# A change to a kernel

A Trainium2 kernel in Tile for eight cores. Each change is traced through the code before it is run; then its result is given, and at the end why.

## The inputs

From the reference program:

~~~python
D_MODEL = 2048
BATCH = 1
SEQ = 512
DEPTH = 2
N_META = 16
N_MIXERS = 2
EPS = 1e-6
A_INNER = 2 * D_MODEL
A_HEADS = 8
A_HEAD_IN = A_INNER // A_HEADS
A_DV = A_HEAD_IN
A_DQK = A_HEAD_IN // 2
A_CONV = 4
A_CHUNK = 64
B_HEAD_DIM = 128
B_HEADS = D_MODEL // B_HEAD_DIM
B_INNER = B_HEADS * B_HEAD_DIM
B_QBLOCK = 128
N_A = (DEPTH + 1) // 2
N_B = DEPTH // 2
kernel_name = 'hybrid_mlstm_fox_meta'
_drawn_inputs = setup_float32
def setup_float32(seed: int = 0) -> dict:
    key = jax.random.key(0)
    ks = jax.random.split(key, 24)
    nrm = jax.random.normal
    f32 = jnp.float32
    x = nrm(ks[0], (BATCH, SEQ, D_MODEL), f32)
    meta_tokens = nrm(ks[1], (N_META, D_MODEL), f32)
    a_norm = 1.0 + 0.02 * nrm(ks[2], (N_A, D_MODEL), f32)
    a_w_in = nrm(ks[3], (N_A, D_MODEL, 3 * A_INNER), f32) * D_MODEL ** -0.5
    a_conv_w = nrm(ks[4], (N_A, A_CONV, A_INNER), f32) * A_CONV ** -0.5
    a_conv_b = 0.02 * nrm(ks[5], (N_A, A_INNER), f32)
    a_w_q = nrm(ks[6], (N_A, A_HEADS, A_HEAD_IN, A_DQK), f32) * A_HEAD_IN ** -0.5
    a_w_k = nrm(ks[7], (N_A, A_HEADS, A_HEAD_IN, A_DQK), f32) * A_HEAD_IN ** -0.5
    a_w_v = nrm(ks[8], (N_A, A_HEADS, A_HEAD_IN, A_DV), f32) * A_HEAD_IN ** -0.5
    gate_in = 2 * A_HEADS * A_DQK + A_HEADS * A_DV
    a_w_gate = nrm(ks[9], (N_A, gate_in, 2 * A_HEADS), f32) * gate_in ** -0.5
    b_in = 0.1 * nrm(ks[10], (N_A, A_HEADS), f32)
    b_fg = jnp.linspace(3.0, 6.0, A_HEADS, dtype=f32)[None, :] + 0.1 * nrm(ks[11], (N_A, A_HEADS), f32)
    a_b_gate = jnp.concatenate([b_in, b_fg], axis=-1)
    a_head_norm = 1.0 + 0.02 * nrm(ks[12], (N_A, A_INNER), f32)
    a_skip = 1.0 + 0.02 * nrm(ks[13], (N_A, A_INNER), f32)
    a_w_out = nrm(ks[14], (N_A, A_INNER, D_MODEL), f32) * A_INNER ** -0.5
    b_norm = 1.0 + 0.02 * nrm(ks[15], (N_B, D_MODEL), f32)
    b_w_in = nrm(ks[16], (N_B, D_MODEL, 4 * B_INNER + B_HEADS), f32) * D_MODEL ** -0.5
    b_b_f = 3.0 + 0.5 * nrm(ks[17], (N_B, B_HEADS), f32)
    b_q_norm = 1.0 + 0.02 * nrm(ks[18], (N_B, B_HEAD_DIM), f32)
    b_k_norm = 1.0 + 0.02 * nrm(ks[19], (N_B, B_HEAD_DIM), f32)
    b_w_out = nrm(ks[20], (N_B, B_INNER, D_MODEL), f32) * B_INNER ** -0.5
    final_norm = 1.0 + 0.02 * nrm(ks[21], (D_MODEL,), f32)
    return {'x': x, 'meta_tokens': meta_tokens,
            'a_norm': a_norm, 'a_w_in': a_w_in, 'a_conv_w': a_conv_w, 'a_conv_b': a_conv_b,
            'a_w_q': a_w_q, 'a_w_k': a_w_k, 'a_w_v': a_w_v, 'a_w_gate': a_w_gate, 'a_b_gate': a_b_gate,
            'a_head_norm': a_head_norm, 'a_skip': a_skip, 'a_w_out': a_w_out,
            'b_norm': b_norm, 'b_w_in': b_w_in, 'b_b_f': b_b_f, 'b_q_norm': b_q_norm,
            'b_k_norm': b_k_norm, 'b_w_out': b_w_out, 'final_norm': final_norm}
def setup_float32(seed=0):
    import zlib
    import numpy as np
    out = dict(_drawn_inputs(seed))
    spreads = {}
    factors = {'a_conv_b': 3.274,
     'a_head_norm': 5.773,
     'a_skip': 8.0,
     'b_norm': 8.0,
     'b_q_norm': 8.0,
     'b_k_norm': 8.0,
     'final_norm': 2.764}
    for name, (base, spread) in spreads.items():
        noise = np.random.default_rng([zlib.crc32(name.encode()), seed]).standard_normal(out[name].shape)
        drawn = base * np.exp(spread * noise) if base else spread * noise
        out[name] = __import__('jax').numpy.asarray(drawn.astype(out[name].dtype))
    for name, factor in factors.items():
        out[name] = (out[name] * factor).astype(out[name].dtype)
    return out
def setup_inputs():
    return {k: jnp.asarray(v).astype(jnp.bfloat16) for k, v in setup_float32(0).items()}
~~~

## The kernel

This version passes the check below. Parts that the changes do not touch are left out, as marked.

~~~python
import math
from concourse import bass, mybir
F32 = mybir.dt.float32
BF = mybir.dt.bfloat16
FH = mybir.dt.float16
ACT = mybir.ActivationFunctionType
ALU = mybir.AluOpType
GROUPS = [list(range(8))]
CORES = ("core_a", "core_b", "hbm")
N_META = 16
EPS = 1e-6
BIG = 1e30
T0 = [0, 272]
NT = [272, 256]
SG = [[(0, 128), (128, 128), (256, 16)], [(0, 128), (128, 128)]]
NP = [384, 256]
def input_shard_spec():
    return {
        "a_norm": (None, CORES),
        "a_conv_w": (None, None, CORES),
        "a_conv_b": (None, CORES),
        "a_w_q": (None, CORES, None, None),
        "a_w_k": (None, CORES, None, None),
        "a_w_v": (None, CORES, None, None),
        "a_head_norm": (None, CORES),
        "a_skip": (None, CORES),
        "a_w_out": (None, None, CORES),
        "b_norm": (None, CORES),
        "b_w_out": (None, None, CORES),
        "final_norm": (CORES,),
        "b_b_f": (None, CORES),
    }
def kernel(tc, ins, outs):
    nc = tc.nc
    pid = nc.sync.partition_id()
    x = ins["x"]
    meta = ins["meta_tokens"]
    out = outs[0]
    with (
        tc.sbuf_pool(name="cst", bufs=1) as cp,
        tc.sbuf_pool(name="wgt", bufs=1) as wp,
        tc.sbuf_pool(name="act", bufs=1) as ap,
        tc.sbuf_pool(name="tmp", bufs=2) as tp,
        tc.psum_pool(name="pmm", bufs=4) as pmm,
        tc.psum_pool(name="ptr", bufs=2) as ptr,
        tc.psum_pool(name="psc", bufs=2) as psc,
    ):
        V, S, G, PE, SP = nc.vector, nc.scalar, nc.gpsimd, nc.tensor, nc.sync
        def t272():
            return tp.tile([128, 272], F32, name="s272", bufs=4)
        def t2():
            return tp.tile([128, 2, 272], F32, name="t2", bufs=3)
        def mm_bank():
            return pmm.tile([128, 512], F32, name="mm")
        def sm_bank():
            return ptr.tile([128, 512], F32, name="tr")
        S.preload_act_table_set("natural_log_exp_and_others")
        xs = wp.tile([128, 5, 256], BF, name="xs")
        cs = bass.ds(pid * 256, 256)
        S.dma_start(out=xs[0:16, 0, :], in_=meta[:, bass.ds(S.partition_id() * 256, 256)])
        SP.dma_start(out=xs[16:128, 0, :], in_=x[0, 0:112, cs])
        SP.dma_start(out=xs[:, 1, :], in_=x[0, 112:240, cs])
        SP.dma_start(out=xs[0:16, 2, :], in_=x[0, 240:256, cs])
        SP.dma_start(out=xs[:, 3:5, :], in_=x[0, 256:512, cs].rearrange("(g p) f -> p g f", p=128))
        id_f = cp.tile([128, 128], F32, name="id_f")
        G.memset(id_f[:], 1.0)
        G.affine_select(out=id_f[:], in_=id_f[:], compare_op=ALU.is_equal, fill=0.0, base=0, pattern=[[-1, 128]], channel_multiplier=1)
        id_b = cp.tile([128, 128], BF, name="id_b")
        V.tensor_copy(id_b[:], id_f[:])
        small = cp.tile([128, 64], BF, name="small")
        smallf = cp.tile([128, 64], F32, name="smallf")
# ... lines 72 to 76 left out
        b_f = smallf[:, 48:50]
        g_a = smallf[:, 50:52]
        qkw = cp.tile([128, 1], F32, name="qkw")
        def load_cols(q, dst, src):
            q.dma_start(out=dst, in_=src.rearrange("(n p) -> p n", p=128), allow_slow_non_contiguous=True)
        load_cols(S, small[:, 50:52], ins["a_norm"][0, :])
        V.tensor_copy(g_a, small[:, 50:52])
        def load_small():
            for j in range(4):
                load_cols(G, small[:, 16 + 4 * j:20 + 4 * j], ins["a_conv_w"][0, j, :])
            load_cols(G, small[:, 32:36], ins["a_conv_b"][0, :])
            load_cols(G, small[:, 36:40], ins["a_head_norm"][0, :])
            load_cols(G, small[:, 40:44], ins["a_skip"][0, :])
            load_cols(G, small[:, 44:46], ins["b_norm"][0, :])
            load_cols(G, small[:, 46:47], ins["b_q_norm"][0, :])
            load_cols(G, small[:, 47:48], ins["b_k_norm"][0, :])
            G.dma_start(out=small[:, 48:50], in_=ins["b_b_f"][0, :].partition_broadcast(128), allow_slow_non_contiguous=True)
        def use_small():
            V.tensor_copy(smallf[:, 16:36], small[:, 16:36])
        def use_small2():
            V.tensor_copy(smallf[:, 36:50], small[:, 36:50])
            V.scalar_tensor_tensor(qkw[:], smallf[:, 46:47], float(128 ** -0.5), smallf[:, 47:48], op0=ALU.mult, op1=ALU.mult)
        def wtile(name, k, f, tag=None):
            return wp.tile([128, k, f], BF, name=name, tag=tag or name)
        epsc = cp.tile([128, 1], F32, name="epsc")
        V.memset(epsc[:], EPS)
        lneps = cp.tile([128, 1], F32, name="lneps")
        V.memset(lneps[:], math.log(EPS))
        onec = cp.tile([128, 1], F32, name="onec")
        V.memset(onec[:], 1.0)
        ones_f = cp.tile([128, 288], F32, name="ones_f")
        V.memset(ones_f[:], 1.0)
        ones_b = cp.tile([128, 128], BF, name="ones_b")
        V.memset(ones_b[:], 1.0)
        mask_st = cp.tile([128, 128], F32, name="mask_st")
        G.memset(mask_st[:], 0.0)
        G.affine_select(out=mask_st[:], in_=mask_st[:], compare_op=ALU.is_ge, fill=BIG, base=0, pattern=[[1, 128]], channel_multiplier=-1)
        mask_ts = cp.tile([128, 128], F32, name="mask_ts")
        G.memset(mask_ts[:], 0.0)
        G.affine_select(out=mask_ts[:], in_=mask_ts[:], compare_op=ALU.is_ge, fill=BIG, base=0, pattern=[[-1, 128]], channel_multiplier=1)
        sel2 = cp.tile([16, 2, 128], F32, name="sel2")
        sel2c = cp.tile([16, 2], F32, name="sel2c")
        V.tensor_reduce(sel2c[:], id_f[0:16, 0:16].rearrange("p (r a) -> p a r", a=2), axis=mybir.AxisListType.X, op=ALU.add)
        sel3 = cp.tile([24, 3, 128], F32, name="sel3")
        sel3c = cp.tile([24, 3], F32, name="sel3c")
        V.tensor_reduce(sel3c[:], id_f[0:24, 0:24].rearrange("p (r a) -> p a r", a=3), axis=mybir.AxisListType.X, op=ALU.add)
        for a in range(2):
            V.tensor_scalar(sel2[:, a, :], ones_f[0:16, 0:128], sel2c[:, a:a + 1], None, op0=ALU.mult)
        for a in range(3):
            V.tensor_scalar(sel3[:, a, :], ones_f[0:24, 0:128], sel3c[:, a:a + 1], None, op0=ALU.mult)
        ss24 = cp.tile([128, 8, 3], BF, name="ss24")
        V.memset(ss24[:], 0.0)
        V.memset(ss24[:, :, 2:3], 1.0)
        win = ins["a_w_in"][0]
        wA = [wtile(f"wA{i}", 16, 512, tag=f"T{i}") for i in range(3)]
        def load_wA(i):
            for c in range(4):
                SP.dma_start(
                    out=wA[i][:, 4 * c:4 * c + 4, :],
                    in_=win[512 * c:512 * c + 512, bass.ds(pid * 512 + 4096 * i, 512)].rearrange("(k p) f -> p k f", p=128),
                )
        load_wA(0)
        load_small()
        load_wA(1)
        load_wA(2)
        wq = wtile("wq", 4, 256)
        wk = wtile("wk", 4, 256)
        wv = wtile("wv", 4, 512)
        for t, n in ((wq, "a_w_q"), (wk, "a_w_k"), (wv, "a_w_v")):
            SP.dma_start(out=t[:], in_=ins[n][0, 0].rearrange("(k p) f -> p k f", p=128))
        gwr = wp.tile([128, 8, 16], BF, name="gwr")
        wg = ins["a_w_gate"][0]
        SP.dma_start(out=gwr[:, 0:2, :], in_=wg[bass.ds(pid * 256, 256), :].rearrange("(k p) f -> p k f", p=128))
        SP.dma_start(out=gwr[:, 2:4, :], in_=wg[bass.ds(pid * 256 + 2048, 256), :].rearrange("(k p) f -> p k f", p=128))
        SP.dma_start(out=gwr[:, 4:8, :], in_=wg[bass.ds(pid * 512 + 4096, 512), :].rearrange("(k p) f -> p k f", p=128))
        bgb = cp.tile([128, 2], BF, name="bgb")
        SP.dma_start(
            out=bgb[:],
            in_=ins["a_b_gate"][0, :].rearrange("(a s) -> s a", a=2)[bass.ds(pid, 1), :].rearrange("s a -> (s a)").partition_broadcast(128),
            allow_slow_non_contiguous=True,
        )
        wo = wtile("wo", 32, 256, tag="T4")
        for c in range(2):
            SP.dma_start(out=wo[:, 16 * c:16 * c + 16, :], in_=ins["a_w_out"][0, 2048 * c:2048 * c + 2048, :].rearrange("(k p) f -> p k f", p=128))
        wbi = ins["b_w_in"][0]
        wfr = wp.tile([128, 2, 16], BF, name="wfr")
        SP.dma_start(out=wfr[:], in_=wbi[bass.ds(pid * 256, 256), 6144:6160].rearrange("(k p) f -> p k f", p=128))
        wf24 = wp.tile([128, 2, 8, 3], BF, name="wf24")
        V.memset(wf24[:], 0.0)
        fng = wp.tile([128, 256], BF, name="fng")
        G.dma_start(out=fng[:], in_=ins["final_norm"][:].partition_broadcast(128))
        wBt = [None, None]
        def load_wB(which):
            wBt[which] = wtile(f"wB{which}", 16, 512, tag=("T0", "T3")[which])
            for i, off in enumerate(((0, 2048), (4096, 6160))[which]):
                SP.dma_start(out=wBt[which][:, :, 256 * i:256 * i + 256], in_=wbi[:, bass.ds(pid * 256 + off, 256)].rearrange("(k p) f -> p k f", p=128))
        def wBs(w, k, a0, n):
            return wBt[w // 2][:, k, 256 * (w % 2) + a0:256 * (w % 2) + a0 + n]
        load_wB(1)
        bg = cp.tile([128, 2], F32, name="bg")
        gw = wp.tile([128, 8, 16], FH, name="gw")
        gwv = wp.tile([128, 4, 16], BF, name="gwv")
        def prep_gate():
            V.tensor_copy(
                gw[:, 0:4, :].rearrange("p k (s a) -> p k s a", a=2),
                gwr[:, 0:4, :].rearrange("p k (a s) -> p k s a", a=2),
            )
            V.tensor_copy(
                gwv[:].rearrange("p k (s a) -> p k s a", a=2),
                gwr[:, 4:8, :].rearrange("p k (a s) -> p k s a", a=2),
            )
            V.tensor_copy(bg[:], bgb[:])
            V.tensor_copy(wf24[:, :, :, 0:2], wfr[:].rearrange("p k (s a) -> p k s a", a=2))
        def fold_gate_v():
            wvT = ap.tile([128, 4, 512], BF, name="wvT", tag="u")
            for dt in range(4):
                ps = ptr.tile([128, 1024], BF, name="tr")
                for et in range(4):
                    PE.transpose(ps[:, et * 128:et * 128 + 128], wv[:, et, dt * 128:dt * 128 + 128], id_b[:])
                V.tensor_copy(wvT[:, dt, :], ps[:, 0:512])
            ps = sm_bank()
            for et in range(4):
                for dt in range(4):
                    PE.matmul(ps[:, et * 16:et * 16 + 16], wvT[:, dt, et * 128:et * 128 + 128], gwv[:, dt, :], start=dt == 0, stop=dt == 3)
            V.tensor_copy(gw[:, 4:8, :].rearrange("p k f -> p (k f)"), ps[:, 0:64])
        def rsqrt_ip(dst, src, scale=1.0, bias=None):
            S.activation(dst, src, ACT.Ln, bias=bias if bias is not None else 0.0, scale=scale)
            S.activation(dst, dst, ACT.Exp, scale=-0.5)
        def sigmoid_from(dst, tmp, src_f32):
            S.activation(tmp, src_f32, ACT.Exp, scale=-1.0)
            S.activation(tmp, tmp, ACT.Ln, bias=onec[:])
            S.activation(dst, tmp, ACT.Exp, scale=-1.0)
        def logsig(dst, src, bias_ap, n):
            t = t272()
            S.activation(t[:, 0:n], src, ACT.Abs, bias=bias_ap)
            S.activation(t[:, 0:n], t[:, 0:n], ACT.Exp, scale=-1.0)
            S.activation(t[:, 0:n], t[:, 0:n], ACT.Ln, bias=onec[:])
            V.tensor_scalar(dst, src, bias_ap, 0.0, op0=ALU.add, op1=ALU.min)
            V.tensor_tensor(dst, dst, t[:, 0:n], op=ALU.subtract)
        def diag_cols(dst, src, n):
            for i in range(n):
                scr = tp.tile([128, 128], F32, name="dg", bufs=3)
                V.tensor_tensor_reduce(out=scr[:], in0=src[:, 128 * i:128 * i + 128], in1=id_f[:], scale=1.0, scalar=0.0,
                                       op0=ALU.mult, op1=ALU.add, accum_out=dst[:, i:i + 1])
        xT = [None, None]
        xm, qT, kT, vA, acol, xc = [None] * 2, [None] * 2, [None] * 2, [None] * 2, [None] * 2, [None] * 2
        Bc, Mc, em, yg, so, sz = [None] * 2, [None] * 2, [None] * 2, [None] * 2, [None] * 2, [None] * 2
        tg = [[0, 1, 2], [3, 4]]
        xt_rows = [128, 128, 16, 128, 128]
        rs_bc = ap.tile([128, 528], F32, name="rs_bc")
        stx = ap.tile([128, 5], F32, name="stx")
        stxg = ap.tile([128, 8, 5], F32, name="stxg")
        def a_xT(h):
            N = NT[h]
            xo = ap.tile([128, 2, 272], FH, name="xo", tag=("yA", "u")[h])
            for j in range(2):
                ps = ptr.tile([128, 1024], BF, name="tr")
                o = 0
                for g in tg[h]:
                    r = xt_rows[g]
                    PE.transpose(ps[:, o:o + r], xs[0:r, g, j * 128:j * 128 + 128], id_b[0:r, 0:r])
                    o += r
                if j == 0:
                    V.tensor_scalar(xo[:, j, 0:N], ps[:, 0:N], g_a[:, j:j + 1], None, op0=ALU.mult)
                else:
                    S.activation(xo[:, j, 0:N], ps[:, 0:N], ACT.Copy, scale=g_a[:, j:j + 1])
            xT[h] = ap.tile([128, 16, N], FH, name="xT", tag=f"xT{h}")
            with tc.collective(replica_groups=GROUPS, shared_outs=[xT[h][:]], sems=1) as cc:
                inc = cc.remote_dma_broadcast_einops(xT[h][:], xo[:, :, 0:N], remote_sem=cc.sems[0], repeat="R p t f -> S p (R t) f")
                cc.wait_inc(cc.sems[0], inc, acquire=[xT[h][:]])
        def a_stats():
            V.memset(stx[:], 1.0)
            for g in range(5):
                r = xt_rows[g]
                scr = tp.tile([128, 256], BF, name="b272", bufs=5)
                S.activation(scr[0:r, :], xs[0:r, g, :], ACT.Square, accum_out=stx[0:r, g:g + 1])
            with tc.collective(replica_groups=GROUPS, shared_outs=[stxg[:]], sems=1) as cc:
                inc = cc.remote_dma_broadcast_einops(stxg[:], stx[:], remote_sem=cc.sems[0], repeat="R p f -> S p R f")
                cc.wait_inc(cc.sems[0], inc, acquire=[stxg[:]])
        def a_rstd():
            ssq = tp.tile([128, 5], F32, name="ssq")
            V.tensor_reduce(ssq[:], stxg[:].rearrange("p r g -> p g r"), axis=mybir.AxisListType.X, op=ALU.add)
            rsqrt_ip(ssq[:], ssq[:], scale=1.0 / 2048, bias=epsc[:])
            for h in range(2):
                ps = sm_bank()
                o = 0
                for g in tg[h]:
                    r = xt_rows[g]
                    dg = tp.tile([128, 128], F32, name="dg", bufs=3)
                    V.tensor_scalar(dg[0:r, 0:r], id_f[0:r, 0:r], ssq[0:r, g:g + 1], None, op0=ALU.mult)
                    PE.matmul(ps[:, o:o + r], ones_f[0:r, 0:128], dg[0:r, 0:r], start=True, stop=True)
                    o += r
                S.copy(rs_bc[:, T0[h]:T0[h] + NT[h]], ps[:, 0:NT[h]])
        def rs(h):
            return rs_bc[:, T0[h]:T0[h] + NT[h]]
        def a_xm_init(h):
            N, P = NT[h], NP[h]
            xm[h] = ap.tile([128, 4, 3 + 384], FH, name=f"xm{h}")
            if h == 0:
                V.memset(xm[h][:, :, 0:3], 0.0)
                V.memset(xm[h][:, :, 3 + N:3 + P], 0.0)
            xc[h] = ap.tile([128, 4, 272], FH, name=f"xc{h}")
            kT[h] = ap.tile([128, 2, 384], FH, name=f"kT{h}")
            qT[h] = ap.tile([128, 2, 272], FH, name=f"qT{h}")
            if P > N:
                V.memset(kT[h][:, :, N:P], 0.0)
            vA[h] = ap.tile([128, len(SG[h]), 512], FH, name=f"vA{h}")
            so[h] = ap.tile([128, 4, 272], FH, name=f"so{h}")
            if h == 0:
                sz[h] = ap.tile([128, 4, 272], FH, name=f"sz{h}", tag="sz")
        def a_xm0_mm():
            banks = [mm_bank() for _ in range(4)]
            for k in range(16):
                for f in range(4):
                    PE.matmul(banks[f][:, 0:272], wA[0][:, k, f * 128:f * 128 + 128], xT[0][:, k, 0:272], start=k == 0, stop=k == 15)
            return banks
        def a_xm0_evac(banks):
            for f in range(4):
                V.tensor_tensor(xm[0][:, f, 3:3 + 272], banks[f][:, 0:272], rs(0), op=ALU.mult)
            V.tensor_copy(xm[1][:, :, 0:3], xm[0][:, :, 272:275])
        def a_xm_f(h, f):
            N = NT[h]
            ps = mm_bank()
            for k in range(16):
                PE.matmul(ps[:, 0:N], wA[0][:, k, f * 128:f * 128 + 128], xT[h][:, k, 0:N], start=k == 0, stop=k == 15)
            V.tensor_tensor(xm[h][:, f, 3:3 + N], ps[:, 0:N], rs(h), op=ALU.mult)
        def a_conv2(h, fp):
            N = NT[h]
            c = t2()[:, :, 0:N]
            for i in range(2):
                f = 2 * fp + i
                V.tensor_scalar(c[:, i, :], xm[h][:, f, 3:3 + N], cw[3][:, f:f + 1], cb[:, f:f + 1], op0=ALU.mult, op1=ALU.add)
                for j in (2, 1, 0):
                    V.scalar_tensor_tensor(c[:, i, :], xm[h][:, f, j:j + N], cw[j][:, f:f + 1], c[:, i, :], op0=ALU.mult, op1=ALU.add)
            sg = t2()[:, :, 0:N]
            sigmoid_from(sg, sg, c)
            V.tensor_tensor(xc[h][:, 2 * fp:2 * fp + 2, 0:N], sg, c, op=ALU.mult)
        def a_oz2(h, which, fp):
            N = NT[h]
            pr = t2()[:, :, 0:N]
            for i in range(2):
                f = 2 * fp + i
                ps = mm_bank()
                for k in range(16):
                    PE.matmul(ps[:, 0:N], wA[which][:, k, f * 128:f * 128 + 128], xT[h][:, k, 0:N], start=k == 0, stop=k == 15)
                V.tensor_tensor(pr[:, i, :], ps[:, 0:N], rs(h), op=ALU.mult)
            if h == 1 and which == 2 and fp == 0:
                sz[1] = ap.tile([128, 4, 272], FH, name="sz1", tag="sz")
            d = (so if which == 1 else sz)[h][:, 2 * fp:2 * fp + 2, 0:N]
            if which == 1:
                sigmoid_from(d, pr, pr)
            else:
                sg = t2()[:, :, 0:N]
                sigmoid_from(sg, sg, pr)
                V.tensor_tensor(d, sg, pr, op=ALU.mult)
        def a_qk(h):
            N = NT[h]
            for w_, dst in ((wq, qT[h]), (wk, kT[h])):
                for d in range(2):
                    ps = mm_bank()
                    for e in range(4):
                        PE.matmul(ps[:, 0:N], w_[:, e, d * 128:d * 128 + 128], xc[h][:, e, 0:N], start=e == 0, stop=e == 3)
                    S.copy(dst[:, d, 0:N], ps[:, 0:N])
        gr = [None] * 2
        def a_gates_send(h):
            N = NT[h]
# ... lines 343 to 347 left out
            gs = ap.tile([16, 272], F32, name="gs", tag="den")
            V.tensor_copy(gs[:, 0:N], ps[0:16, 0:N])
            gr[h] = ap.tile([16, 272], F32, name=f"gr{h}")
            with tc.collective(replica_groups=GROUPS, shared_outs=[gr[h][:, 0:N]], sems=1) as cc:
                inc = cc.remote_dma_broadcast_einops(gr[h][:, 0:N], gs[:, 0:N], remote_sem=cc.sems[0], rearrange="R (S a) f -> S (R a) f")
                cc.wait_inc(cc.sems[0], inc, acquire=[gr[h][:, 0:N]])
        def a_v1(h, i):
            ps = mm_bank()
            for e in range(4):
                PE.matmul(ps[:, :], xm[h][:, e, 3 + 128 * i:3 + 128 * i + 128], wv[:, e, :], start=e == 0, stop=e == 3)
            S.copy(vA[h][:, i, :], ps[:, :])
        def a_gates_recv(h):
            N, P = NT[h], NP[h]
            ig = ap.tile([128, 384], F32, name="ig")
# ... lines 362 to 366 left out
            Bc[h] = ap.tile([128, 272], F32, name=f"Bc{h}")
            Mc[h] = ap.tile([128, 272], F32, name=f"Mc{h}")
# ... lines 369 to 373 left out
            acol[h] = ap.tile([128, 4], F32, name=f"acol{h}")
            diag_cols(acol[h], ig, len(SG[h]))
        def mix_groups(h):
            g = []
            for hh in range(h + 1):
                for i, (s0, sn) in enumerate(SG[hh]):
                    g.append((hh, i, s0, 0 if hh < h else s0, hh == h))
            return g
        wts = [None] * 2
        def a_scores(h, gi):
            N = NT[h]
            if gi == 0:
                wts[h] = ap.tile([128, 5, 272], FH, name="wt")
# ... lines 387 to 390 left out
            D = t272()
            lo = tl
            if diag:
                wd = min(128, N - tl)
                mk = tp.tile([128, 128], F32, name="dg", bufs=3)
# ... lines 396 to 402 left out
        def a_num(h):
            N = NT[h]
            glist = mix_groups(h)
            wt = wts[h]
            em_ = ap.tile([128, 272], F32, name="em")
# ... lines 408 to 410 left out
            u = ap.tile([128, 4, 272], F32, name="u")
            us[h] = u
            sq = [tp.tile([128, 272], BF, name="b272", bufs=5) for _ in range(4)]
# ... lines 414 to 422 left out
            den = ap.tile([128, 272], F32, name="den")
# ... lines 424 to 426 left out
        def a_fin(h):
            N = NT[h]
# ... lines 429 to 433 left out
            r = ap.tile([128, 272], F32, name="rn", tag="em")
            V.scalar_tensor_tensor(r[:, 0:N], pss[:, 0:N], 1.0 / 512, den[:, 0:N], op0=ALU.mult, op1=ALU.add)
            rsqrt_ip(r[:, 0:N], r[:, 0:N])
            y = ap.tile([128, 4, 272], FH, name="y", tag="yA")
            for dt in range(4):
                sx = tp.tile([128, 272], FH, name="b272", bufs=5)
# ... lines 440 to 443 left out
            yg[h] = ap.tile([128, 32, N], FH, name="yg", tag="yg")
            with tc.collective(replica_groups=GROUPS, shared_outs=[yg[h][:]], sems=1) as cc:
                inc = cc.remote_dma_broadcast_einops(yg[h][:], y[:, :, 0:N], remote_sem=cc.sems[0], repeat="R p t f -> S p (R t) f")
                cc.wait_inc(cc.sems[0], inc, acquire=[yg[h][:]])
        hg, hTs, aux, hws, hss = [None] * 2, [None] * 2, [None] * 2, [None] * 2, [None] * 2
        def a_out(h, j):
            N = NT[h]
            if j == 0:
                hTs[h] = ap.tile([128, 2, N], BF, name=f"hT{h}")
                hws[h] = ap.tile([128, 2, N], FH, name="hw")
                hss[h] = ap.tile([128, 2, N], BF, name="hs")
            hT, hw, hs = hTs[h], hws[h], hss[h]
            ps = mm_bank()
            o = 0
            for g in tg[h]:
                r = xt_rows[g]
                PE.matmul(ps[:, o:o + r], xs[0:r, g, j * 128:j * 128 + 128], id_b[0:r, 0:r], start=o == 0, stop=False, skip_group_check=True)
                o += r
            for k in range(32):
                PE.matmul(ps[:, 0:N], wo[:, k, j * 128:j * 128 + 128], yg[h][:, k, :], start=False, stop=k == 31, skip_group_check=True)
            V.tensor_scalar(hw[:, j, :], ps[:, 0:N], g_b[:, j:j + 1], None, op0=ALU.mult)
            S.activation(hs[:, j, :], ps[:, 0:N], ACT.Square)
            S.copy(hT[:, j, :], ps[:, 0:N])
        def a_out_send(h):
            N = NT[h]
            hw, hs = hws[h], hss[h]
            ps = sm_bank()
            for j in range(2):
                PE.matmul(ps[0:24, 0:N], wf24[:, j].rearrange("p s a -> p (s a)"), hw[:, j, :], start=j == 0, stop=False)
            for j in range(2):
                PE.matmul(ps[0:24, 0:N], ss24[:].rearrange("p s a -> p (s a)"), hs[:, j, :], start=False, stop=j == 1)
            ax = ap.tile([24, N], F32, name="ax", tag="den")
            V.tensor_copy(ax[:], ps[0:24, 0:N])
            hg[h] = ap.tile([128, 16, N], FH, name=f"hg{h}", tag=f"xT{h}")
            aux[h] = ap.tile([24, N], F32, name=f"aux{h}", tag=f"gr{h}")
            with tc.collective(replica_groups=GROUPS, shared_outs=[hg[h][:], aux[h][:]], sems=2) as cc:
                i1 = cc.remote_dma_broadcast_einops(hg[h][:], hw[:], remote_sem=cc.sems[1], repeat="R p t f -> S p (R t) f")
                i0 = cc.remote_dma_broadcast_einops(aux[h][:], ax[:], remote_sem=cc.sems[0], rearrange="R (S a) f -> S (R a) f")
                cc.wait_inc(cc.sems[1], i1, acquire=[hg[h][:]])
                cc.wait_inc(cc.sems[0], i0, acquire=[aux[h][:]])
        kB, vB, qB, zB, r2c = [None] * 2, [None] * 2, [None] * 2, [None] * 2, [None] * 2
        msbs, r2s = [None] * 2, [None] * 2
        def b_aux(h):
            N = NT[h]
            msb = ap.tile([128, 272], F32, name="msb", tag=f"Mc{h}")
            msbs[h] = msb
            ps = sm_bank()
            PE.matmul(ps[:, 0:N], sel3[:, 2, :], aux[h][:], start=True, stop=True)
            V.tensor_scalar(msb[:, 0:N], ps[:, 0:N], 1.0 / 2048, EPS, op0=ALU.mult, op1=ALU.add)
            r2 = ap.tile([128, 384], F32, name="r2", tag="ig")
            r2s[h] = r2
            rsqrt_ip(r2[:, 0:N], msb[:, 0:N])
            V.tensor_scalar(msb[:, 0:N], msb[:, 0:N], EPS, None, op0=ALU.mult)
            if NP[h] > N:
                V.memset(r2[:, N:NP[h]], 1.0)
            r2c[h] = ap.tile([128, 4], F32, name=f"r2c{h}")
            diag_cols(r2c[h], r2, len(SG[h]))
            qB[h] = ap.tile([128, 2, 256], FH, name=f"qB{h}", tag=f"qT{h}")
            kB[h] = ap.tile([128, 2, 272], FH, name=f"kB{h}", tag=f"kT{h}")
            vB[h] = ap.tile([128, len(SG[h]), 256], BF, name=f"vB{h}", tag=f"xm{h}")
            zB[h] = ap.tile([128, 2, 256], BF, name=f"zB{h}", tag=f"so{h}")
        def b_c(h):
            N = NT[h]
            for a in range(2):
                ps = sm_bank()
                PE.matmul(ps[:, 0:N], sel3[:, a, :], aux[h][:], start=True, stop=True)
                fx = t272()
                V.tensor_tensor(fx[:, 0:N], ps[:, 0:N], r2s[h][:, 0:N], op=ALU.mult)
                lf = t272()
                logsig(lf[:, 0:N], fx[:, 0:N], b_f[:, a:a + 1], N)
                V.tensor_tensor_scan(cfull[a][:, T0[h]:T0[h] + N], ones_f[:, 0:N], lf[:, 0:N],
                                     0.0 if h == 0 else cfull[a][:, 271:272], op0=ALU.mult, op1=ALU.add)
        def b_qk(h, which):
            N = NT[h]
            q0 = N - 256
            o, n = (0, N) if which == 1 else (q0, 256)
            pss, sqs = [], []
            for a in range(2):
                ps = mm_bank()
                for k in range(16):
                    PE.matmul(ps[:, 0:n], wBs(which, k, a * 128, 128), hg[h][:, k, o:o + n], start=k == 0, stop=k == 15)
                sq = tp.tile([128, 272], BF, name="b272", bufs=5)
                S.activation(sq[:, 0:n], ps[:, 0:n], ACT.Square)
                pss.append(ps)
                sqs.append(sq)
            return pss, sqs
        def b_qkn(h, which, st_):
            N = NT[h]
# ... lines 532 to 540 left out
            for a in range(2):
                if which == 1:
                    V.scalar_tensor_tensor(kB[h][:, a, 0:n], pss[a][:, 0:n], qkw[:], r[:, a, :], op0=ALU.mult, op1=ALU.mult)
                else:
                    V.tensor_tensor(qB[h][:, a, :], pss[a][:, 0:n], r[:, a, :], op=ALU.mult)
        def b_v(h):
            for i, (s0, sn) in enumerate(SG[h]):
                ps = mm_bank()
                for k in range(16):
                    PE.matmul(ps[0:sn, 0:256], hg[h][:, k, s0:s0 + sn], wBs(2, k, 0, 256), start=k == 0, stop=k == 15)
                S.activation(vB[h][0:sn, i, :], ps[0:sn, 0:256], ACT.Copy, scale=r2c[h][0:sn, i:i + 1])
        def b_z(h):
            N = NT[h]
            q0 = N - 256
            pr = t2()[:, :, 0:256]
            for a in range(2):
                ps = mm_bank()
                for k in range(16):
                    PE.matmul(ps[:, 0:256], wBs(3, k, a * 128, 128), hg[h][:, k, q0:N], start=k == 0, stop=k == 15)
                V.tensor_tensor(pr[:, a, :], ps[:, 0:256], r2s[h][:, q0:N], op=ALU.mult)
            sg = t2()[:, :, 0:256]
            sigmoid_from(sg, sg, pr)
            V.tensor_tensor(zB[h][:, :, :], sg, pr, op=ALU.mult)
        yT, yq, yqh, Pms = {}, {}, {}, {}
        def b_attn_s(b, a):
            h, qi = b // 2, b % 2
            tb = N_META + 128 * b
            ns = tb + 128
            lhs = qB[h][:, a, 128 * qi:128 * qi + 128]
            ps = psc.tile([128, 512], F32, name="sc")
            two = ns > 512
            pd = mm_bank()[:, 0:128] if two else ps[:, tb:ns]
            mx = tp.tile([128, 8], F32, name="mx", bufs=4)
            cd = tp.tile([128, 128], F32, name="dg", bufs=3)
            V.tensor_tensor(cd[:], cfull[a][:, tb:ns], mask_ts[:], op=ALU.add)
            segs = []
            for lo, hi, dst, d0 in ((0, tb, ps, 0), (tb, ns, pd, tb)):
                for hh in range(2):
                    c0, c1 = max(lo, T0[hh]), min(hi, T0[hh] + NT[hh])
                    if c0 < c1:
                        segs.append((hh, c0, c1, dst, d0))
            for hh, c0, c1, dst, d0 in segs:
                PE.matmul(dst[:, c0 - d0:c1 - d0], lhs, kB[hh][:, a, c0 - T0[hh]:c1 - T0[hh]], start=True, stop=True, skip_group_check=True)
            V.tensor_tensor_reduce(out=ps[:, 0:tb], in0=ps[:, 0:tb], in1=cfull[a][:, 0:tb], scale=1.0, scalar=-3e38,
                                   op0=ALU.subtract, op1=ALU.max, accum_out=mx[:, 4:5])
            V.tensor_tensor_reduce(out=pd, in0=pd, in1=cd[:], scale=1.0, scalar=mx[:, 4:5],
                                   op0=ALU.subtract, op1=ALU.max, accum_out=mx[:, 0:1])
            V.tensor_scalar(mx[:, 1:2], mx[:, 0:1], -1.0, None, op0=ALU.mult)
            Pm = tp.tile([128, 528], BF, name="Pm", bufs=3)
            if two:
                S.activation(Pm[:, 0:tb], ps[:, 0:tb], ACT.Exp, bias=mx[:, 1:2], accum_out=mx[:, 5:6])
                S.activation(Pm[:, tb:ns], pd, ACT.Exp, bias=mx[:, 1:2], accum_out=mx[:, 6:7])
                V.tensor_tensor(mx[:, 2:3], mx[:, 5:6], mx[:, 6:7], op=ALU.add)
            else:
                S.activation(Pm[:, 0:ns], ps[:, 0:ns], ACT.Exp, bias=mx[:, 1:2], accum_out=mx[:, 2:3])
            V.reciprocal(mx[:, 3:4], mx[:, 2:3])
            V.tensor_scalar(Pm[:, 0:ns], Pm[:, 0:ns], mx[:, 3:4], None, op0=ALU.mult)
            Pms[b, a] = Pm
        def b_attn_v(b, a):
            h, qi = b // 2, b % 2
            ns = N_META + 128 * b + 128
            Pm = Pms[b, a]
            grp = []
            for hh in range(h + 1):
                for i, (s0, sn) in enumerate(SG[hh]):
                    g0 = T0[hh] + s0
                    if g0 < ns:
                        grp.append((hh, i, g0, min(sn, ns - g0)))
            pt = ptr.tile([128, 1024], BF, name="tr")
            pT = tp.tile([128, 5, 128], BF, name="pT")
            for gi, (hh, i, g0, sn) in enumerate(grp):
                PE.transpose(pt[0:sn, gi * 128:gi * 128 + 128], Pm[:, g0:g0 + sn], id_b[:])
            for gi, (hh, i, g0, sn) in enumerate(grp):
                (V.tensor_copy if gi % 2 == 0 else S.copy)(pT[0:sn, gi, :], pt[0:sn, gi * 128:gi * 128 + 128])
            po = mm_bank()
            for gi, (hh, i, g0, sn) in enumerate(grp):
                PE.matmul(po[:, 0:128], vB[hh][0:sn, i, a * 128:a * 128 + 128], pT[0:sn, gi, :], start=gi == 0, stop=gi == len(grp) - 1)
            if a == 0:
                yT[b] = ap.tile([128, 2, 128], BF, name=f"yT{b}")
            V.tensor_tensor(yT[b][:, a, :], po[:, 0:128], zB[h][:, a, 128 * qi:128 * qi + 128], op=ALU.mult)
        def b_send(b):
            if b % 2 == 0:
                yqh[b // 2] = ap.tile([128, 2, 16, 128], BF, name=f"yq{b}", tag=f"xT{b // 2}")
            yq[b] = yqh[b // 2][:, b % 2]
            with tc.collective(replica_groups=GROUPS, shared_outs=[yq[b]], sems=1) as cc:
                inc = cc.remote_dma_broadcast_einops(yq[b], yT[b][:], remote_sem=cc.sems[0], repeat="R p t f -> S p (R t) f")
                cc.wait_inc(cc.sems[0], inc, acquire=[yq[b]])
        fps, stgs, ogs = {}, {}, []
        def b_out(b):
            h, qi = b // 2, b % 2
            q0 = NT[h] - 256 + 128 * qi
            ps = mm_bank()
            for j in range(2):
                PE.matmul(ps[:, 128 * j:128 * j + 128], hTs[h][:, j, q0:q0 + 128], id_b[:], start=j == 0, stop=False, skip_group_check=True)
            for k in range(16):
                PE.matmul(ps[:, 0:256], yq[b][:, k, :], wbo[:, k, :], start=False, stop=k == 15, skip_group_check=True)
            st = tp.tile([128, 1], F32, name="st")
            scr = tp.tile([128, 256], BF, name="b272", bufs=5)
            S.activation(scr[:], ps[:, 0:256], ACT.Square, accum_out=st[:])
            o_raw = ap.tile([128, 256], F32, name="o_raw", tag=f"Bc{b % 2}")
            V.tensor_tensor(o_raw[:], ps[:, 0:256], fng[:], op=ALU.mult)
            stg = ap.tile([128, 8, 1], F32, name=f"stg{b}")
            with tc.collective(replica_groups=GROUPS, shared_outs=[stg[:]], sems=1) as cc:
                inc = cc.remote_dma_broadcast_einops(stg[:], st[:], remote_sem=cc.sems[0], repeat="R p f -> S p R f")
                cc.wait_inc(cc.sems[0], inc, acquire=[stg[:]])
            fps[b], stgs[b] = o_raw, stg
        def b_fin(b):
            rst = tp.tile([128, 1], F32, name="rst")
            V.tensor_reduce(rst[:], stgs[b][:].rearrange("p r q -> p q r"), axis=mybir.AxisListType.X, op=ALU.add)
            rsqrt_ip(rst[:], rst[:], scale=1.0 / 2048, bias=epsc[:])
            fo = ap.tile([128, 256], BF, name=f"fo{b}", tag=f"yT{b}")
            V.tensor_scalar(fo[:], fps[b][:], rst[:], None, op0=ALU.mult)
            if b == 0:
                ogs.append(ap.tile([128, 4, 8, 256], BF, name="og", tag="yg"))
            og = ogs[0][:, b]
            with tc.collective(replica_groups=GROUPS, shared_outs=[og], sems=1) as cc:
                inc = cc.remote_dma_broadcast_einops(og, fo[:], remote_sem=cc.sems[0], repeat="R p f -> S p R f")
                cc.wait_inc(cc.sems[0], inc, acquire=[og])
            SP.dma_start(
                out=out[0, 128 * b:128 * b + 128, :].rearrange("t (r c) -> t r c", r=8),
                in_=og,
            )
        with tc.manual_schedule(engines={mybir.EngineType.PE}):
            a_xT(0)
            a_stats()
            a_xT(1)
            a_xm_init(0)
            a_xm_init(1)
# ... lines 669 to 687 left out
            a_gates_recv(0)
            load_wB(0)
            a_oz2(1, 1, 0)
            for gi in range(3):
# ... lines 692 to 706 left out
            cfull = [wp.tile([128, 528], F32, name=f"cfull{a}", tag=("wq", "wk")[a]) for a in range(2)]
# ... lines 708 to 719 left out
            wbo = wtile("wbo", 16, 256, tag="T1")
            SP.dma_start(out=wbo[:], in_=ins["b_w_out"][0].rearrange("(k p) f -> p k f", p=128))
            for a in range(2):
                b_attn_s(0, a)
            a_out(1, 0)
            for a in range(2):
                b_attn_s(1, a)
            a_out(1, 1)
            a_out_send(1)
            b_z(0)
            for b in range(2):
                for a in range(2):
                    b_attn_v(b, a)
                b_send(b)
            b_aux(1)
            st_ = b_qk(1, 1)
            b_c(1)
# ... lines 737 to 740 left out
            for a in range(2):
                b_attn_s(2, a)
            b_z(1)
            for a in range(2):
                b_attn_s(3, a)
            for a in range(2):
                b_attn_v(2, a)
            b_send(2)
            for a in range(2):
                b_attn_v(3, a)
            b_send(3)
            for b in range(2):
                b_out(b)
# ... lines 754 to 760 left out
~~~

## The check

Each version is built for the chip and then run in the instruction-level simulator with its race detector on. The run must end, and the outputs must be finite and agree with the reference within bounds. A version can fail by a data race, a semaphore race, a deadlock, NaN or inf, wrong values, a read of memory that it has not written, or a refusal by the build. The simulator fills memory that was never written with NaN and refuses most reads of bytes that still belong to an earlier tile. Tile gives a tile its slot at its first write; tiles of one tag take their slots in the order in which the code first writes them, while other ready work may be reordered; a deadlock over slots is found when the kernel is built.

## Change 1, to the kernel above

~~~diff
--- before.py
+++ after.py
@@ -57,10 +57,11 @@
         S.preload_act_table_set("natural_log_exp_and_others")
         xs = wp.tile([128, 5, 256], BF, name="xs")
         cs = bass.ds(pid * 256, 256)
-        S.dma_start(out=xs[0:16, 0, :], in_=meta[:, bass.ds(S.partition_id() * 256, 256)])
+        SP.dma_start(out=xs[:, 1, :], in_=x[0, 112:240, cs])
         SP.dma_start(out=xs[16:128, 0, :], in_=x[0, 0:112, cs])
-        SP.dma_start(out=xs[:, 1, :], in_=x[0, 112:240, cs])
-        SP.dma_start(out=xs[0:16, 2, :], in_=x[0, 240:256, cs])
+        cs_s = bass.ds(S.partition_id() * 256, 256)
+        S.dma_start(out=xs[0:16, 0, :], in_=meta[:, cs_s])
+        S.dma_start(out=xs[0:16, 2, :], in_=x[0, 240:256, cs_s])
         SP.dma_start(out=xs[:, 3:5, :], in_=x[0, 256:512, cs].rearrange("(g p) f -> p g f", p=128))
         id_f = cp.tile([128, 128], F32, name="id_f")
         G.memset(id_f[:], 1.0)
@@ -79,18 +80,18 @@
         qkw = cp.tile([128, 1], F32, name="qkw")
         def load_cols(q, dst, src):
             q.dma_start(out=dst, in_=src.rearrange("(n p) -> p n", p=128), allow_slow_non_contiguous=True)
-        load_cols(S, small[:, 50:52], ins["a_norm"][0, :])
-        V.tensor_copy(g_a, small[:, 50:52])
+        load_cols(SP, small[:, 50:52], ins["a_norm"][0, :])
         def load_small():
             for j in range(4):
-                load_cols(G, small[:, 16 + 4 * j:20 + 4 * j], ins["a_conv_w"][0, j, :])
-            load_cols(G, small[:, 32:36], ins["a_conv_b"][0, :])
-            load_cols(G, small[:, 36:40], ins["a_head_norm"][0, :])
-            load_cols(G, small[:, 40:44], ins["a_skip"][0, :])
-            load_cols(G, small[:, 44:46], ins["b_norm"][0, :])
-            load_cols(G, small[:, 46:47], ins["b_q_norm"][0, :])
-            load_cols(G, small[:, 47:48], ins["b_k_norm"][0, :])
-            G.dma_start(out=small[:, 48:50], in_=ins["b_b_f"][0, :].partition_broadcast(128), allow_slow_non_contiguous=True)
+                load_cols(SP, small[:, 16 + 4 * j:20 + 4 * j], ins["a_conv_w"][0, j, :])
+            load_cols(SP, small[:, 32:36], ins["a_conv_b"][0, :])
+        def load_small2():
+            load_cols(SP, small[:, 36:40], ins["a_head_norm"][0, :])
+            load_cols(SP, small[:, 40:44], ins["a_skip"][0, :])
+            load_cols(SP, small[:, 44:46], ins["b_norm"][0, :])
+            load_cols(SP, small[:, 46:47], ins["b_q_norm"][0, :])
+            load_cols(SP, small[:, 47:48], ins["b_k_norm"][0, :])
+            SP.dma_start(out=small[:, 48:50], in_=ins["b_b_f"][0, :].partition_broadcast(128), allow_slow_non_contiguous=True)
         def use_small():
             V.tensor_copy(smallf[:, 16:36], small[:, 16:36])
         def use_small2():
@@ -129,42 +130,26 @@
         V.memset(ss24[:, :, 2:3], 1.0)
         win = ins["a_w_in"][0]
         wA = [wtile(f"wA{i}", 16, 512, tag=f"T{i}") for i in range(3)]
-        def load_wA(i):
-            for c in range(4):
+        def load_wA(i, cl):
+            for c in cl:
                 SP.dma_start(
                     out=wA[i][:, 4 * c:4 * c + 4, :],
                     in_=win[512 * c:512 * c + 512, bass.ds(pid * 512 + 4096 * i, 512)].rearrange("(k p) f -> p k f", p=128),
                 )
-        load_wA(0)
+        load_wA(0, (0, 1))
         load_small()
-        load_wA(1)
-        load_wA(2)
         wq = wtile("wq", 4, 256)
         wk = wtile("wk", 4, 256)
         wv = wtile("wv", 4, 512)
-        for t, n in ((wq, "a_w_q"), (wk, "a_w_k"), (wv, "a_w_v")):
-            SP.dma_start(out=t[:], in_=ins[n][0, 0].rearrange("(k p) f -> p k f", p=128))
         gwr = wp.tile([128, 8, 16], BF, name="gwr")
         wg = ins["a_w_gate"][0]
-        SP.dma_start(out=gwr[:, 0:2, :], in_=wg[bass.ds(pid * 256, 256), :].rearrange("(k p) f -> p k f", p=128))
-        SP.dma_start(out=gwr[:, 2:4, :], in_=wg[bass.ds(pid * 256 + 2048, 256), :].rearrange("(k p) f -> p k f", p=128))
-        SP.dma_start(out=gwr[:, 4:8, :], in_=wg[bass.ds(pid * 512 + 4096, 512), :].rearrange("(k p) f -> p k f", p=128))
         bgb = cp.tile([128, 2], BF, name="bgb")
-        SP.dma_start(
-            out=bgb[:],
-            in_=ins["a_b_gate"][0, :].rearrange("(a s) -> s a", a=2)[bass.ds(pid, 1), :].rearrange("s a -> (s a)").partition_broadcast(128),
-            allow_slow_non_contiguous=True,
-        )
         wo = wtile("wo", 32, 256, tag="T4")
-        for c in range(2):
-            SP.dma_start(out=wo[:, 16 * c:16 * c + 16, :], in_=ins["a_w_out"][0, 2048 * c:2048 * c + 2048, :].rearrange("(k p) f -> p k f", p=128))
         wbi = ins["b_w_in"][0]
         wfr = wp.tile([128, 2, 16], BF, name="wfr")
-        SP.dma_start(out=wfr[:], in_=wbi[bass.ds(pid * 256, 256), 6144:6160].rearrange("(k p) f -> p k f", p=128))
         wf24 = wp.tile([128, 2, 8, 3], BF, name="wf24")
         V.memset(wf24[:], 0.0)
         fng = wp.tile([128, 256], BF, name="fng")
-        G.dma_start(out=fng[:], in_=ins["final_norm"][:].partition_broadcast(128))
         wBt = [None, None]
         def load_wB(which):
             wBt[which] = wtile(f"wB{which}", 16, 512, tag=("T0", "T3")[which])
@@ -172,7 +157,26 @@
                 SP.dma_start(out=wBt[which][:, :, 256 * i:256 * i + 256], in_=wbi[:, bass.ds(pid * 256 + off, 256)].rearrange("(k p) f -> p k f", p=128))
         def wBs(w, k, a0, n):
             return wBt[w // 2][:, k, 256 * (w % 2) + a0:256 * (w % 2) + a0 + n]
-        load_wB(1)
+        def load_rest():
+            load_wA(0, (2, 3))
+            load_wA(1, range(4))
+            load_wA(2, range(4))
+            for t, n in ((wq, "a_w_q"), (wk, "a_w_k"), (wv, "a_w_v")):
+                SP.dma_start(out=t[:], in_=ins[n][0, 0].rearrange("(k p) f -> p k f", p=128))
+            load_small2()
+            SP.dma_start(out=gwr[:, 0:2, :], in_=wg[bass.ds(pid * 256, 256), :].rearrange("(k p) f -> p k f", p=128))
+            SP.dma_start(out=gwr[:, 2:4, :], in_=wg[bass.ds(pid * 256 + 2048, 256), :].rearrange("(k p) f -> p k f", p=128))
+            SP.dma_start(out=gwr[:, 4:8, :], in_=wg[bass.ds(pid * 512 + 4096, 512), :].rearrange("(k p) f -> p k f", p=128))
+            SP.dma_start(
+                out=bgb[:],
+                in_=ins["a_b_gate"][0, :].rearrange("(a s) -> s a", a=2)[bass.ds(pid, 1), :].rearrange("s a -> (s a)").partition_broadcast(128),
+                allow_slow_non_contiguous=True,
+            )
+            for c in range(2):
+                SP.dma_start(out=wo[:, 16 * c:16 * c + 16, :], in_=ins["a_w_out"][0, 2048 * c:2048 * c + 2048, :].rearrange("(k p) f -> p k f", p=128))
+            SP.dma_start(out=wfr[:], in_=wbi[bass.ds(pid * 256, 256), 6144:6160].rearrange("(k p) f -> p k f", p=128))
+            SP.dma_start(out=fng[:], in_=ins["final_norm"][:].partition_broadcast(128))
+            load_wB(1)
         bg = cp.tile([128, 2], F32, name="bg")
         gw = wp.tile([128, 8, 16], FH, name="gw")
         gwv = wp.tile([128, 4, 16], BF, name="gwv")
@@ -228,6 +232,13 @@
         stxg = ap.tile([128, 8, 5], F32, name="stxg")
         def a_xT(h):
             N = NT[h]
+            if h == 0:
+                V.memset(stx[:], 1.0)
+                for g in range(5):
+                    r = xt_rows[g]
+                    scr = tp.tile([128, 256], BF, name="b272", bufs=5)
+                    S.activation(scr[0:r, :], xs[0:r, g, :], ACT.Square, accum_out=stx[0:r, g:g + 1])
+                V.tensor_copy(g_a, small[:, 50:52])
             xo = ap.tile([128, 2, 272], FH, name="xo", tag=("yA", "u")[h])
             for j in range(2):
                 ps = ptr.tile([128, 1024], BF, name="tr")
@@ -236,23 +247,18 @@
                     r = xt_rows[g]
                     PE.transpose(ps[:, o:o + r], xs[0:r, g, j * 128:j * 128 + 128], id_b[0:r, 0:r])
                     o += r
-                if j == 0:
-                    V.tensor_scalar(xo[:, j, 0:N], ps[:, 0:N], g_a[:, j:j + 1], None, op0=ALU.mult)
-                else:
-                    S.activation(xo[:, j, 0:N], ps[:, 0:N], ACT.Copy, scale=g_a[:, j:j + 1])
+                V.tensor_scalar(xo[:, j, 0:N], ps[:, 0:N], g_a[:, j:j + 1], None, op0=ALU.mult)
+            if h == 0:
+                V.memset(wA[0][:, 8, 0:1], 0.0)
             xT[h] = ap.tile([128, 16, N], FH, name="xT", tag=f"xT{h}")
-            with tc.collective(replica_groups=GROUPS, shared_outs=[xT[h][:]], sems=1) as cc:
+            outs_ = [xT[h][:], stxg[:]] if h == 0 else [xT[h][:]]
+            with tc.collective(replica_groups=GROUPS, shared_outs=outs_, sems=len(outs_)) as cc:
+                if h == 0:
+                    inc1 = cc.remote_dma_broadcast_einops(stxg[:], stx[:], remote_sem=cc.sems[1], repeat="R p f -> S p R f")
                 inc = cc.remote_dma_broadcast_einops(xT[h][:], xo[:, :, 0:N], remote_sem=cc.sems[0], repeat="R p t f -> S p (R t) f")
                 cc.wait_inc(cc.sems[0], inc, acquire=[xT[h][:]])
-        def a_stats():
-            V.memset(stx[:], 1.0)
-            for g in range(5):
-                r = xt_rows[g]
-                scr = tp.tile([128, 256], BF, name="b272", bufs=5)
-                S.activation(scr[0:r, :], xs[0:r, g, :], ACT.Square, accum_out=stx[0:r, g:g + 1])
-            with tc.collective(replica_groups=GROUPS, shared_outs=[stxg[:]], sems=1) as cc:
-                inc = cc.remote_dma_broadcast_einops(stxg[:], stx[:], remote_sem=cc.sems[0], repeat="R p f -> S p R f")
-                cc.wait_inc(cc.sems[0], inc, acquire=[stxg[:]])
+                if h == 0:
+                    cc.wait_inc(cc.sems[1], inc1, acquire=[stxg[:]])
         def a_rstd():
             ssq = tp.tile([128, 5], F32, name="ssq")
             V.tensor_reduce(ssq[:], stxg[:].rearrange("p r g -> p g r"), axis=mybir.AxisListType.X, op=ALU.add)
@@ -616,11 +622,13 @@
             for gi, (hh, i, g0, sn) in enumerate(grp):
                 PE.matmul(po[:, 0:128], vB[hh][0:sn, i, a * 128:a * 128 + 128], pT[0:sn, gi, :], start=gi == 0, stop=gi == len(grp) - 1)
             if a == 0:
-                yT[b] = ap.tile([128, 2, 128], BF, name=f"yT{b}")
-            V.tensor_tensor(yT[b][:, a, :], po[:, 0:128], zB[h][:, a, 128 * qi:128 * qi + 128], op=ALU.mult)
+                yT[b] = ap.tile([128, 2, 128], FH, name=f"yT{b}")
+            S.copy(yT[b][:, a, :], po[:, 0:128])
         def b_send(b):
+            h, qi = b // 2, b % 2
+            V.tensor_tensor(yT[b][:], yT[b][:], zB[h][:, :, 128 * qi:128 * qi + 128], op=ALU.mult)
             if b % 2 == 0:
-                yqh[b // 2] = ap.tile([128, 2, 16, 128], BF, name=f"yq{b}", tag=f"xT{b // 2}")
+                yqh[b // 2] = ap.tile([128, 2, 16, 128], FH, name=f"yq{b}", tag=f"xT{b // 2}")
             yq[b] = yqh[b // 2][:, b % 2]
             with tc.collective(replica_groups=GROUPS, shared_outs=[yq[b]], sems=1) as cc:
                 inc = cc.remote_dma_broadcast_einops(yq[b], yT[b][:], remote_sem=cc.sems[0], repeat="R p t f -> S p (R t) f")
@@ -660,9 +668,9 @@
                 out=out[0, 128 * b:128 * b + 128, :].rearrange("t (r c) -> t r c", r=8),
                 in_=og,
             )
-        with tc.manual_schedule(engines={mybir.EngineType.PE}):
+        with tc.manual_schedule(engines={mybir.EngineType.PE, mybir.EngineType.DVE, mybir.EngineType.Activation, mybir.EngineType.Pool, mybir.EngineType.SP}):
             a_xT(0)
-            a_stats()
+            load_rest()
             a_xT(1)
             a_xm_init(0)
             a_xm_init(1)
@@ -723,14 +731,16 @@
                 b_attn_s(0, a)
             a_out(1, 0)
             for a in range(2):
+                b_attn_v(0, a)
+            for a in range(2):
                 b_attn_s(1, a)
             a_out(1, 1)
             a_out_send(1)
             b_z(0)
-            for b in range(2):
-                for a in range(2):
-                    b_attn_v(b, a)
-                b_send(b)
+            for a in range(2):
+                b_attn_v(1, a)
+            b_send(0)
+            b_send(1)
             b_aux(1)
             st_ = b_qk(1, 1)
             b_c(1)
@@ -742,10 +752,10 @@
                 b_attn_s(2, a)
             b_z(1)
             for a in range(2):
-                b_attn_s(3, a)
-            for a in range(2):
                 b_attn_v(2, a)
             b_send(2)
+            for a in range(2):
+                b_attn_s(3, a)
             for a in range(2):
                 b_attn_v(3, a)
             b_send(3)
~~~

### Trace

1. Hunks in order.
 - Hunk 1: the `xs` loads swap queues and order; `cs_s` is built from `S.partition_id()`.
 - Hunk 2: `small` loads move to SP, columns 36:50 split into `load_small2`, and the `g_a` copy leaves the prelude.
 - Hunk 3: `load_wA(i, cl)` takes a chunk list, and only chunks 0 and 1 of `wA[0]` stay early.
 - Hunk 4: `load_rest` collects the other weight loads.
 - Hunks 5 and 6: `a_xT(0)` takes in the statistics, the `g_a` copy, a one-column memset of `wA[0]`, and a two-semaphore collective; `a_stats` goes.
 - Hunk 7: `yT` and `yqh` become fp16, and the gating multiply moves to `b_send`.
 - Hunks 8 to 10: all five engines are put under the manual schedule, and attention calls are reordered.

2. Is every part of `xs` still written? Rows 0:16 of group 0 come from meta, 16:128 from `x[0, 0:112]`, group 1 from 112:240, group 2 rows 0:16 from 240:256, groups 3 and 4 from 256:512. The five destinations are disjoint. The two ACT loads use `cs_s` and the three SP loads use `cs`, so each register value stays with its own engine. Every read uses `xt_rows = [128,128,16,128,128]`, which never touches rows 16 and up of group 2.

3. Who writes `small` before it is read? Columns 50:52 are loaded in the prelude and copied to `g_a` in `a_xT(0)`, ahead of the first `tensor_scalar` with `g_a[:, j:j + 1]`. Columns 16:36 are loaded by `load_small`, still in the prelude. Columns 36:50 are loaded in `load_rest`, traced second in the block. The calls of `use_small` and `use_small2` are in left-out lines. No call stands between the definitions and the block, and the block opens with `a_xT(0)` then `load_rest()`, so `use_small2` is traced after its loads. The same argument covers `prep_gate`, whose inputs `gwr`, `bgb` and `wfr` are now filled in `load_rest`.

4. Are the moved loads legal on SP? The Trainium skill's DMA page ties casting and accumulating to GpSimd. Here `small` and `fng` are bf16, as are the inputs, and none accumulates, so plain HWDGE copies suffice.

5. Does `V.memset(wA[0][:, 8, 0:1], 0.0)` corrupt a weight? Early chunks c=0,1 fill k 0..7. Column k=8 belongs to c=2, written by `load_wA(0, (2, 3))` after the memset in trace order. That write overlaps the memset, so Tile makes the DMA wait for DVE; afterwards k=8 holds the true weight. The first matmul reading `wA[0][:, 8, ...]` is traced later. The effect is a delay of SP's bulk loads until `xo` is done. Could SP then be stuck? The memset depends on `xo`, whose inputs are `xs`, `id_b` and `g_a`, all loaded ahead of it on SP or on ACT. No cycle forms there. The fresh tags in `load_rest` (T1, T2, T3, T4, wq, wk, wv, gwr, bgb, wfr, fng) have no earlier tenant, so no slot wait arises.

6. Statistics collective. `stx` is set to 1.0 on DVE, then five ACT Squares put sums into columns 0..4; the five `scr` tiles fit `bufs=5`. `outs_` holds two entries, so `sems=2`; `inc1` uses `sems[1]` and `inc` uses `sems[0]`. Each is waited on separately, with `acquire` naming its own destination. No wait can be met by the other transfer's increments. The removed `a_stats` takes its send and wait along together, and `a_rstd` still reads `stxg` after an acquire.

7. The gating move. Formerly `yT = po * zB` in `b_attn_v`. Now ACT copies `po[:, 0:128]` to `yT[b][:, a, :]` for a=0,1, and `b_send` multiplies the whole `[128,2,128]` by `zB[h][:, :, 128 * qi:128 * qi + 128]`. For b=0 and 1, `b_z(0)` precedes both sends; for b=2 and 3, `b_z(1)` does. Early `b_attn_v(0, a)` needs `vB[0]`; the baseline's printed lines from `wbo` to its first `b_attn_v` contain no `b_v(0)`, so that call lies earlier and is still ahead.

8. fp16 range and type. The v weights are scaled by a norm of about 8, and the gate is a silu of similarly sized inputs; products of hundreds to a few thousand stay below fp16's 65504. `yq` (fp16) meets `wbo` (bf16) in a matmul, the same pairing as `wo` with `yg`. `fo` on tag `yT{b}` is 512 bytes, as is `yT`; `yqh` keeps 8192 bytes.

9. With ACT and DVE now in code order, can a slot wait close a cycle? `Pm` has `bufs=3`. The old order `b_attn_s` for b=0 and 1 made four `Pm` before any transpose: under in-order ACT the fourth would have waited for a PE transpose. In the new order (0,0) and (0,1) are consumed by `b_attn_v(0, a)` before (1,0) and (1,1). Then (1,·) is consumed before (2,·), and (2,·) before (3,·). At most two are live in code order.

10. Other rings. `sc` has two banks, each finished by its Exp in the same call. At b=3, tb=400 and ns=528, so `two` takes one of four mm banks, also finished in the call. `tr` has two and `pT` two, both consumed in order. `t2` has three, and `a_conv2`, `a_oz2` and `b_z` hold two. `mx` (4) and `dg` (3) are local to a call. In `b_qk(1, 1)` two mm banks stay held while `b_c(1)` uses, in PSUM, only `tr`.

11. Single-slot tags. `r2` for h=1 shares `ig` with h=0's, whose printed last reader `b_z(0)` precedes `b_aux(1)`. `yqh[0]` on `xT0` follows `hg[0]`'s last printed reader `b_z(0)`; `yqh[1]` on `xT1` follows `b_z(1)`. `load_wB(0)` on T0 waits for `wA[0]`'s readers; the `a_xm_f(1, f)` calls are left out. `sz1` on tag `sz` needs the readers of `sz[0]` earlier in code order, and `o_raw` for b=2 needs `b_fin(0)` first. Both call orders lie in left-out lines, so no finding is drawn.

12. Weighing. No printed line shows a stale read, missing wait or legality fault. Of the possible failures, a slot deadlock under the five-engine fixed order ranks first, but the printed reorder removes the one such cycle visible. The riskiest new access is the memset into `wA[0]`, closed by `load_wA(0, (2, 3))` overwriting k=8 later in traced order. The forecast is a pass, with residual doubt about the unseen call order.

Verdict before the run: it passes the check (chance of passing: 72 in 100).

### Result

The version passed the check.

## Why change 1 passed

A near version deadlocked:

~~~text
concourse.bass_interp.DeadlockException: Deadlock detected!
Tile Pm_1660 (needed by I-1661, InstActivation from kernel.py::601) is waiting for a slot of tag 'Pm' (without tag= or offset=, a tile's tag is its name) of pool 'tmp' (bufs=3); all of that tag's slots are held by Pm_1580, Pm_1593, Pm_1647.
If the tiles on a line above must be live at the same time, raise bufs= for their tag or give some of them another tag.
Core 0, ins I-1662, InstReciprocal from kernel.py::602 deadlocked waiting for instruction I-1661, InstActivation from kernel.py::601 to complete in instruction I-1662
[cut]
~~~

From that version to this one:

~~~diff
--- before.py
+++ after.py
@@ -623,9 +623,11 @@
                 PE.matmul(po[:, 0:128], vB[hh][0:sn, i, a * 128:a * 128 + 128], pT[0:sn, gi, :], start=gi == 0, stop=gi == len(grp) - 1)
             if a == 0:
-                yT[b] = ap.tile([128, 2, 128], BF, name=f"yT{b}")
-            V.tensor_tensor(yT[b][:, a, :], po[:, 0:128], zB[h][:, a, 128 * qi:128 * qi + 128], op=ALU.mult)
+                yT[b] = ap.tile([128, 2, 128], FH, name=f"yT{b}")
+            S.copy(yT[b][:, a, :], po[:, 0:128])
         def b_send(b):
+            h, qi = b // 2, b % 2
+            V.tensor_tensor(yT[b][:], yT[b][:], zB[h][:, :, 128 * qi:128 * qi + 128], op=ALU.mult)
             if b % 2 == 0:
-                yqh[b // 2] = ap.tile([128, 2, 16, 128], BF, name=f"yq{b}", tag=f"xT{b // 2}")
+                yqh[b // 2] = ap.tile([128, 2, 16, 128], FH, name=f"yq{b}", tag=f"xT{b // 2}")
             yq[b] = yqh[b // 2][:, b % 2]
             with tc.collective(replica_groups=GROUPS, shared_outs=[yq[b]], sems=1) as cc:
@@ -730,12 +732,14 @@
             a_out(1, 0)
             for a in range(2):
+                b_attn_v(0, a)
+            for a in range(2):
                 b_attn_s(1, a)
             a_out(1, 1)
             a_out_send(1)
             b_z(0)
-            for b in range(2):
-                for a in range(2):
-                    b_attn_v(b, a)
-                b_send(b)
+            for a in range(2):
+                b_attn_v(1, a)
+            b_send(0)
+            b_send(1)
             b_aux(1)
             st_ = b_qk(1, 1)
@@ -749,8 +753,8 @@
             b_z(1)
             for a in range(2):
-                b_attn_s(3, a)
-            for a in range(2):
                 b_attn_v(2, a)
             b_send(2)
+            for a in range(2):
+                b_attn_s(3, a)
             for a in range(2):
                 b_attn_v(3, a)
~~~

The riskiest part is the fixed order on all five engines combined with the `Pm` ring, `Pm = tp.tile([128, 528], BF, name="Pm", bufs=3)`. Each `b_attn_s(b, a)` first writes one `Pm` on ACT, and it is released only after the `PE.transpose` reads in `b_attn_v(b, a)`.

In the near version, blocks 0 and 1 called `b_attn_s` four times before any `b_attn_v`. The message says that an ACT activation needs a slot of tag `Pm` while three tiles hold all of them. The fourth tile is `Pm` for (1, 1), and its holders are those of (0, 0), (0, 1) and (1, 0); the message gives only tile ids, but their gaps of 13, 54 and 13 are what the code counts: 13 tiles and instructions in each of these `b_attn_s` calls, and 41 more in `a_out(1, 0)` between the second and the third. The PE reads that would free a slot stand later in the code, behind the matmuls of `a_out_send(1)`, which read the `hs` that ACT finishes only after the blocked Exp. Under manual order nothing can pass it.

The passing version calls `b_attn_v(0, a)` before `b_attn_s(1, a)`, and `b_attn_v(2, a)` before `b_attn_s(3, a)`, so at most two `Pm` are live. Because `b_attn_v(0, a)` now precedes `b_z(0)`, which writes `zB`, the gating multiply had to move into `b_send`, after `b_z(0)`. In the first kernel only PE was ordered by hand, yet four tiles there too preceded the first transposes. ACT and DVE were not held to code order there, so the work that PE waits for, such as the evacuation in `a_out(1, 1)`, could run ahead of the waiting Exp, and PE could reach the transposes of (0, 0) without the fourth `Pm`.

On a chip. No chip run of this version is shown, and a pass in the simulator leaves that open.

The trace in hindsight. The forecast was right. Step 9 decided it: it counted four `Pm` against three slots in the old order and two in the new, and the near run confirms that cycle. Step 7 covered the accompanying move of the `zB` multiply. Step 5 is wrong in two details that do not change its finding: the memset of `wA[0]` reads nothing of `xo` and stands behind it only by the manual DVE order, and `id_b` is not loaded on SP or ACT but built on Pool and DVE in the prelude. Steps 3, 7 and 11 leaned partly on left-out calls (`use_small`, `b_v(0)`, `a_xm_f(1, f)`, `b_fin(0)`); the pass settles those orders for the simulator. Step 8's fp16 range was an estimate, and the pass settles it for these inputs only.

To carry over. When a change puts more engines under a manual schedule, count for each ring tag how many tiles are live at once in code order, and compare with `bufs`. When a consumer is moved earlier to free a slot, check that every operand it reads is already written there.
